# A change to a kernel

A Trainium2 kernel in raw Bass. Each change is traced through the code before it is run; then its result is given, and at the end why.

## The inputs

From the reference program:

~~~python
D_MODEL = 2048
BATCH = 1
SEQ = 256
DEPTH = 1
DEC_BATCH = 8
DEC_SEQ = 1
PAST_LEN = 2048
PAGE_SIZE = 128
NSA_HEADS = 16
NSA_KV_HEADS = 2
NSA_GROUP = NSA_HEADS // NSA_KV_HEADS
NSA_DH = 64
CMP_BLOCK = 32
CMP_STRIDE = 16
CMP_SPAN = CMP_BLOCK // CMP_STRIDE
CMP_HIDDEN = 64
SEL_BLOCK = 64
SEL_TOPK = 16
SEL_FORCE = 1.0e6
NSA_WINDOW = 512
DIL_PAIRS = ((128, 1), (512, 4), (2048, 16))
DIL_GROUPS = len(DIL_PAIRS)
DIL_HPG = 4
DIL_HEADS = DIL_GROUPS * DIL_HPG
DIL_DH = 128
ROPE_THETA = 500000.0
ROPE_FRACTION = 4
RMS_EPS = 1e-6
D_FF = ((8 * D_MODEL + 3 * 256 - 1) // (3 * 256)) * 256
Q_BLOCK = 128
NEG_INF = -1e30
NSA_Q_W = NSA_HEADS * NSA_DH
NSA_KV_W = 3 * 2 * NSA_KV_HEADS * NSA_DH
NSA_GATE_W = 3 * NSA_HEADS
DIL_QKV_W = 3 * DIL_HEADS * DIL_DH
MERGE_W = 2 * D_MODEL
PROJ_W = NSA_Q_W + NSA_KV_W + NSA_GATE_W + DIL_QKV_W + MERGE_W
DIL_OUT_W = DIL_HPG * DIL_DH
kernel_name = 'adaln_nsa_dilated_parallel_decoder_step'
~~~

The reference program's inputs, by name, type and shape:

~~~text
x_prompt: float32 [1, 256, 2048]
x_sample: float32 [8, 1, 2048]
cache_cmp_kv: float32 [1, 160, 128, 2, 2, 64]
cache_sel_kv: float32 [1, 160, 128, 2, 2, 64]
cache_win_kv: float32 [1, 8, 512, 2, 2, 64]
cache_dil1_kv: float32 [1, 8, 128, 2, 4, 128]
cache_dil2_kv: float32 [1, 8, 512, 2, 4, 128]
cache_dil3_kv: float32 [1, 8, 2048, 2, 4, 128]
page_table: int32 [8, 16]
c_prompt: float32 [1, 2048]
c_sample: float32 [8, 2048]
w_ada: float32 [1, 2048, 12288]
b_ada: float32 [1, 12288]
norm1_g: float32 [1, 2048]
w_in: float32 [1, 2048, 10544]
cmp_w1: float32 [1, 2, 32, 64, 64]
cmp_w2: float32 [1, 2, 64, 64]
cmp_pe: float32 [1, 2, 32, 64]
w_br_nsa: float32 [1, 1024, 2048]
w_br_dil: float32 [1, 512, 2048]
w_out: float32 [1, 2048, 2048]
norm2_g: float32 [1, 2048]
w_gate: float32 [1, 2048, 5632]
w_up: float32 [1, 2048, 5632]
w_down: float32 [1, 5632, 2048]
normf_g: float32 [2048]
~~~

## The kernel

This version passes the check below. Parts that the changes do not touch are left out, as marked.

~~~python
from contextlib import ExitStack
import numpy as np
import concourse.bass as bass
import concourse.mybir as mybir
from concourse.alu_op_type import AluOpType as ALU
F32 = mybir.dt.float32
F32R = mybir.dt.float32r
I32 = mybir.dt.int32
U32 = mybir.dt.uint32
ACT = mybir.ActivationFunctionType
AX = mybir.AxisListType
P = 128
D = 2048
KT = D // P
RD = 32
TP, B = 256, 8
# ... lines 17 to 26 left out
WIN = 512
DIL = ((128, 1), (512, 4), (2048, 16))
NG, HG, DD = 3, 4, 128
DHEADS = NG * HG
# ... lines 31 to 35 left out
C_MERGE = C_DIL + 3 * DHEADS * DD
PROJ_W = C_MERGE + 2 * D
CW = 256
SLOT = KT * CW
# ... lines 40 to 107 left out
class Signal:
    def __init__(self, sem, seen):
        self.sem, self.seen, self.marks, self.n = sem, seen, {}, 0
    def mark(self, *key, by=1):
        self.n += by
        if key:
            assert key not in self.marks, key
            self.marks[key] = self.n
        return self.sem, by
    def at(self, *key):
        if self.seen is None:
            return self.sem, 1
        return self.sem, self.seen[key]
# ... lines 121 to 137 left out
def program(nc, i_, o_, ctx, seen):
    signals = {}
    def sem(name):
        return ctx.enter_context(nc.semaphore(name))
# ... lines 142 to 144 left out
    WORDS = 53192
    mem_at = -(-nc.sbuf_base // 32) * 32
    mem = ctx.enter_context(nc.sbuf_tensor("mem", [P, WORDS], F32))
# ... lines 148 to 153 left out
    def part(words, at=None):
        a = top[0] if at is None else at
        if at is None:
            top[0] += -(-words // 8) * 8
        assert a + words <= WORDS, (a + words, WORDS)
        return mem[:, a:a + words]
# ... lines 160 to 166 left out
    ident, ones = const("ident"), const("ones")
# ... lines 168 to 183 left out
    def slot(s, k=KT, n=CW):
        a = ring0 + s * SLOT if s < 3 else fourth
        return piece(a, SLOT, F32)[:, 0:k * n].rearrange("p (k n) -> p k n", n=n)
# ... lines 187 to 241 left out
    late = mem[:, at0 + 1540:at0 + 2352]
# ... lines 243 to 246 left out
    qn = mem[:, at0:at0 + 384].rearrange("p (j r) -> p j r", r=RD)
    Pn = mem[:, at0 + 384:at0 + 768].rearrange("p (g h r) -> p g h r", g=NG, h=HG)
    oR = wide[:, 0:B * P].rearrange("p (b f) -> p b f", f=P)
    win = mem[:, at0:at0 + 1024].rearrange("p (u t f) -> p u t f", u=2, t=4)
    oRd = mem[:, at0 + 768:at0 + 768 + P]
    prod = mem[:, region + KT * T:region + (KT + 4) * T].rearrange("p (j t) -> p j t", t=T)
    xs8 = rstd[:, 0:B].unsqueeze(1)
    mT = mem[:, region:region + KT * T].rearrange("p (j t) -> p j t", t=T)
    fT = mem[:, region:region + FT * T].rearrange("p (j t) -> p j t", t=T)
    fourth = region + FT * T
    assert fourth + SLOT <= WORDS
    spare = fourth + SLOT
    dead_consts = CONST["cos_nsa"][0]
    def tiles_at(*runs):
# ... lines 261 to 270 stand in the diff
    m_low = tiles_at((region, KT))
    KD = FT // 4
    down_high = [spare, spare + KD * P, dead_consts, dead_consts + KD * P]
    f_high = tiles_at((hT0, 16), (oN0, 12), (spare + 2 * KD * P, 16))
# ... lines 275 to 282 left out
    c_rows = mem[:, region:region + D]
    c_silu = mem[:, region + D:region + 2 * D]
    x_tm = mem[:, region + 2 * D:region + 4 * D].rearrange("p (q f) -> p q f", q=QT)
    x_ts = mem[:, region + 4 * D:region + 5 * D]
    vec_rows = mem[:, region + 5 * D:region + 5 * D + 2 * P].rearrange("p (u f) -> p u f", u=2)
    assert region + 5 * D + 512 <= fourth
    ada_row = tmp.rearrange("p j t -> p (j t)")[:, 0:1024].rearrange("p (u n) -> p u n", u=2)
    y_tm, y_ts = x_tm, x_ts
    pages = ctx.enter_context(nc.sbuf_tensor("pages", [P, B], I32))
    runs = ctx.enter_context(nc.sbuf_tensor("runs", [P, B], U32))
    bank = [ctx.enter_context(nc.psum_tensor(f"bank{n}", [P, 512], F32)) for n in range(8)]
    const_loaded = sem("const_loaded")
    rows_loaded = sem("rows_loaded")
    loaded = [signal(f"slot{s}_loaded") for s in range(4)]
    pe_, act_, dve_ = signal("pe_step"), signal("act_step"), signal("dve_step")
# ... lines 298 to 306 left out
    caches_copied = signal("caches_copied")
    ada_in = [signal(f"ada_weights{s}_in") for s in range(4)]
# ... lines 309 to 314 left out
    ff_high, ff_low, ff_half = sem("ffn_high_parts"), sem("ffn_low_parts"), sem("ffn_halves_used")
    nf_sq, nf_used = sem("last_norm_squares"), sem("last_norm_squares_used")
    dn_high, dn_low, dn_half = sem("down_high_parts"), sem("down_low_parts"), sem("down_halves_used")
    dn_t, dn_kept = sem("down_products"), sem("down_kept")
    w_ld = {ph: [sem(f"{ph}_loaded{s}") for s in range(4)] for ph in ("merge", "wout", "ffn", "down")}
    w_ada, w_in, w_out = i_["w_ada"][0], i_["w_in"][0], i_["w_out"][0]
# ... lines 321 to 326 left out
    TILES = [("gate", 0)] + [(("k", "v")[j % 2], j // 2) for j in range(6)] + [("q", j) for j in range(8)] \
        + [(k, h) for k in ("dq", "dk", "dv") for h in range(DHEADS)]
    NT = len(TILES)
# ... lines 330 to 342 left out
    LASTN = NT - 1
    UNITS = [("n", qt, h) for h in range(H) for qt in range(QT)] + [("d", qt, h) for h in range(HG) for qt in range(QT)]
    NU = len(UNITS)
    def blocks(u):
# ... lines 347 to 353 left out
        return [(g * W + kb * P, P, tmV[:, kb, g * HG + h, :]) for g in range(NG) for kb in range(qt + 1)]
    block = ctx.enter_context(nc.Block())
    @block.sync
    def _(sp):
        sp.dma_start(c_all, i_["const"][:, 0:CONST_P]).then_inc(const_loaded, 16)
        sp.dma_start(c_rows[0:1, :], i_["c_prompt"]).then_inc(rows_loaded, 16)
        sp.dma_start(c_rows[1:1 + B, :], i_["c_sample"]).then_inc(rows_loaded, 16)
        sp.dma_start(vec_rows[0:96, 0, :], i_["b_ada"][0].rearrange("(j f) -> j f", f=P)).then_inc(rows_loaded, 16)
        for n, v in enumerate((i_["norm1_g"][0], i_["norm2_g"][0], i_["normf_g"])):
# ... lines 363 to 384 stand in the diff
                w1 = i_["cmp_w1"][0].rearrange("s (m l) d e -> (l d) s m e", l=2)
                for s in range(2):
                    for j in range(2):
                        sp.dma_start(w1p[:, s, :, j, :], w1[:, s, 8 * j:8 * j + 8, :]).then_inc(rows_loaded, 16)
# ... lines 389 to 400 stand in the diff
        sp.dma_start(before_c, i_["const"][:, before_at:eye_at]).then_inc(sample_const, 16)
        for u in range(5 * B):
            s, b, kind = u % 3, u % B, u // B
            flat = slot(s).rearrange("p k n -> p (k n)")
            if kind in (1, 2):
# ... lines 406 to 410 left out
                sp.dma_start(win[:, w], i_["cache_win_kv"][0, b].rearrange("(p t) s h d -> p t s (h d)", t=4)[:, :, kv])\
                    .then_inc(*win_in[w].mark("use", u, by=16))
            elif kind >= 3:
                sp.wait_ge(*pe_.at("used", u - 3))
                kv = kind - 3
                for g, (w, d) in enumerate(DIL):
                    src = i_[f"cache_dil{g + 1}_kv"][0, b].rearrange("(n r) s h d -> n r s (h d)", r=d)[:, 0, kv]
                    sp.dma_start(flat[:, g * 512:(g + 1) * 512], src)\
                        .then_inc(*loaded[s].mark(*(("use", u) if g == 2 else ()), by=16))
# ... lines 420 to 422 left out
        def merge_load(s, col):
            if s < 2:
                sp.dma_start(slot(s), rows(w_in, bass.ds(col, CW))).then_inc(w_ld["merge"][s], 16)
            else:
                sp.dma_start(slot(2)[:, 0:8, :], rows(w_bn, slice(0, CW))).then_inc(w_ld["merge"][2], 16)
                sp.dma_start(slot(2)[:, 8:12, :], rows(w_bd, slice(0, CW))).then_inc(w_ld["merge"][2], 16)
        for s in range(3):
            sp.wait_ge(*pe_.at("used", 5 * B - 1 - (5 * B - 1 - s) % 3))
            merge_load(s, (C_MERGE, C_MERGE + D, 0)[s])
        with sp.Fori(1, 8) as i:
            cols = [sp.snap(i * CW + C_MERGE), sp.snap(i * CW + (C_MERGE + D))]
# ... lines 434 to 437 left out
        for i in range(2):
            for s in range(4):
# ... lines 440 to 444 left out
                sp.dma_start(slot(s), rows(w_out, slice((4 * i + s) * CW, (4 * i + s + 1) * CW))).then_inc(w_ld["wout"][s], 16)
        for s in range(4):
            sp.wait_ge(wo_half, 10 + 2 * s)
            sp.dma_start(slot(s), rows((w_gate, w_up)[s % 2], bass.ds((s // 2) * CW, CW))).then_inc(w_ld["ffn"][s], 16)
        with sp.Fori(1, 11) as i:
            cols = [sp.snap(i * (2 * CW)), sp.snap(i * (2 * CW) + CW)]
            for s in range(4):
                sp.wait_ge(ff_half, i * 8 + (2 * s - 6))
                sp.dma_start(slot(s), rows((w_gate, w_up)[s % 2], bass.ds(cols[s // 2], CW)))\
                    .then_inc(w_ld["ffn"][s], 16)
        def down_load(s, col):
            sp.dma_start(slot(s, KD), w_down[s * KD * P:(s + 1) * KD * P, col].rearrange("(k p) n -> p k n", p=P))\
                .then_inc(w_ld["down"][s], 16)
        for s in range(4):
            sp.wait_ge(ff_half, 80 + 2 * s + 2)
            down_load(s, bass.ds(0, CW))
        with sp.Fori(1, 8) as i:
            col = sp.snap(i * CW)
            for s in range(4):
                sp.wait_ge(dn_half, i * 8 + (2 * s - 6))
                down_load(s, bass.ds(col, CW))
        for k in range(0, KT, 4):
            sp.wait_ge(*act_.at("y", k + 2))
            sp.wait_ge(*dve_.at("y", k + 3))
            cols = slice(k * P, (k + 4) * P)
            sp.dma_start(o_["y_prompt"][0].rearrange("(q p) f -> p q f", p=P)[:, :, cols], y_tm[:, :, cols])\
                .then_inc(*outs_stored.mark(by=16))
        sp.dma_start(o_["y_sample"].rearrange("b o f -> (b o) f"), y_ts[0:B, :]).then_inc(*outs_stored.mark("y", by=16))
        sp.wait_ge(*outs_stored.at("y"))
        sp.wait_ge(*caches_copied.at("all"))
# ... lines 475 to 477 left out
    @block.gpsimd
    def _(pool):
        def gathers(uses):
# ... lines 481 to 515 stand in the diff
        mm, turn = nc.tensor.matmul, nc.tensor.transpose
        pe.wait_ge(const_loaded, 16)
        pe.wait_ge(rows_loaded, 8 * 16)
        pe.wait_ge(*dve_.at("silu"))
        for k in range(KT):
            last = turn(bank[0][:, 9 * k:9 * k + 9], c_silu[0:9, k * P:(k + 1) * P], ident[0:9, 0:9])
        last.then_inc(*pe_.mark("siluT"))
        turn(bank[1][:, 0:96], vec_rows[0:96, 0, :], ident[0:96, 0:96])
        turn(bank[1][:, 96:144], vec_rows[0:48, 1, :], ident[0:48, 0:48]).then_inc(*pe_.mark("vecT"))
        for k in range(KT):
# ... lines 526 to 528 left out
            for q in range(QT):
                turn(z[:, q * P:(q + 1) * P], x_tm[:, q, k * P:(k + 1) * P], ident)
            turn(z[:, TP:T], x_ts[0:B, k * P:(k + 1) * P], ident[0:B, 0:B]).then_inc(*pe_.mark("xT", k))
        pe.wait_ge(*dve_.at("siluP"))
        pe.wait_ge(*dve_.at("vecT"))
        pe.wait_ge(*dve_.at("xT", KT - 1))
# ... lines 535 to 561 stand in the diff
        for k in range(KT):
            stat("n1", k)
        pe.wait_ge(*act_.at("h", "n1"))
        pe.wait_ge(*dve_.at("h", "n1"))
        def rope(n):
# ... lines 567 to 572 left out
            mm(bank[4 + n % 2][:, 0:T], const("rot_nsa" if kind in "kq" else "rot_dil"), tmp[:, n % 3, :],
# ... lines 574 to 577 left out
        def token_major(n):
# ... lines 579 to 583 left out
            for q in range(QT):
                turn(bank[6 + n % 2][:, q * P:(q + 1) * P], source(n)[:, q * P:(q + 1) * P], ident)
            turn(bank[6 + n % 2][0:B, TP:TP + P], source(n)[:, TP:T], ident).then_inc(*pe_.mark("tm", n))
        for n in range(NT + 2):
            if n < NT:
# ... lines 589 to 601 left out
                last.then_inc(*pe_.mark("acc", n))
            if n == 1:
# ... lines 604 to 606 left out
                turn(bank[6][0:B, 128:176], tmp[0:48, 0, TP:T], ident[0:48, 0:48]).then_inc(*pe_.mark("gateT"))
# ... lines 608 to 614 left out
        def compress_turns(tag, pairs, kTc, nt):
            for sh in range(4):
                for half in range(max(1, nt // 4)):
                    i = sh * max(1, nt // 4) + half
                    for t in range(min(nt, 4)):
                        tt = half * 4 + t
                        src = pairs[:, tt, sh * P:(sh + 1) * P]
# ... lines 622 to 654 left out
        pe.wait_ge(*dve_.at("roped", NT - DHEADS - 1))
        compress_turns("p", pairsP, kTcP, 1)
        compress("p", kTcP, 1)
        def scores(u):
# ... lines 659 to 662 left out
            if kind == "n":
                kv, g = h // G, h % G
                r = slice(kv * DH, (kv + 1) * DH)
                q = qK[r, g, qt * P:(qt + 1) * P]
                for br in range(2):
                    mm(bank[0][:, br * W:(br + 1) * W], q, kT[r, br + 1, 0:W], start=True, stop=True)
                mm(bank[1][:, 0:NBP], q, kcP[r, 0:NBP], start=True, stop=True).then_inc(*pe_.mark("s", u))
            else:
                for g in range(NG):
                    z = bank[0][:, g * W:(g + 1) * W] if g < 2 else bank[1][:, 0:W]
                    last = mm(z, dqk[:, g * HG + h, qt * P:(qt + 1) * P], dqk[:, DHEADS + g * HG + h, 0:W], start=True, stop=True)
                last.then_inc(*pe_.mark("s", u))
        def probs(u):
# ... lines 676 to 678 left out
            for n, (c, k, _) in enumerate(blocks(u)):
                last = turn(bank[2 + n // 4][0:k, (n % 4) * P:(n % 4 + 1) * P], E[:, u % 2, c:c + k], ident)
            last.then_inc(*pe_.mark("pt", u))
        def pv(u):
# ... lines 683 to 689 left out
            for n, (c, k, v) in enumerate(bl):
                last = mm(out, v, PT[0:k, n * P:(n + 1) * P], start=(n == 0), stop=(n == len(bl) - 1))
            last.then_inc(*pe_.mark("pv", u))
        pe.wait_ge(*act_.at("kvc", "p"))
        pe.wait_ge(*dve_.at("kvc", "p"))
        pe.wait_ge(*act_.at("tm", LASTN))
# ... lines 696 to 705 stand in the diff
        NX = 4 * B
        for x in range(NX + 2):
            if x < NX:
                b, kv, eighth = x // 4, x % 4 // 2, x % 2
                if x % 4 == 0:
                    pe.wait_ge(*pages_in[b % 3].at("use", b))
                for half, e in enumerate((act_, dve_)):
                    if x >= 2:
                        pe.wait_ge(*e.at("cx", x - 2))
                    for t in range(4):
                        last = turn(bank[4 + 2 * (x % 2) + half][:, t * P:(t + 1) * P],
                                    slot(b % 3)[:, 8 * eighth + 4 * half + t, kv * P:(kv + 1) * P], ident)
# ... lines 718 to 720 left out
            if x >= 2 and x % 2 == 0:
# ... lines 722 to 724 left out
                for sh in (2 * kv, 2 * kv + 1):
                    for l in range(8):
                        last = mm(bank[b % 2][:, sh * P:(sh + 1) * P], w1p[:, kv, l, :, :].rearrange("p j e -> p (j e)"),
                                  KS[:, sh * 1024 + l * P:sh * 1024 + (l + 1) * P], start=(l == 0), stop=(l == 7))
                last.then_inc(*pe_.mark("hid" if kv else "hx", b))
            if x >= 5 and (x - 5) % 4 == 0 and (x - 5) // 4 < B:
# ... lines 731 to 733 left out
                for h in range(2):
                    mm(bank[2][h * 64:(h + 1) * 64, 0:NBS], w2[0:64, 0, :], gl[:, h, 0:NBS], start=True, stop=True)
                for h in range(2):
                    last = mm(bank[2][0:NBS, P + h * 64:P + (h + 1) * 64], gl[:, 2 + h, 0:NBS], w2[0:64, 1, :], start=True, stop=True)
                last.then_inc(*pe_.mark("kvc", b))
            if x >= 6 and (x - 6) % 4 == 0 and (x - 6) // 4 < B - 1:
                b = (x - 6) // 4
                pe.wait_ge(*act_.at("kvc", b))
                mm(bank[3][:, 0:NBS], qbd[:, b, :], kcS[:, 0:NBS], start=(b == 0), stop=(b == B - 1)).then_inc(*pe_.mark("cs", b))
        b = B - 1
        pe.wait_ge(*act_.at("kvc", b))
        mm(bank[3][:, 0:NBS], qbd[:, b, :], kcS[:, 0:NBS], start=False, stop=True).then_inc(*pe_.mark("cs", b))
        pe.wait_ge(*dve_.at("cp"))
        mm(bank[0][0:H, 0:NBS], const("group"), pcmp[:, 0:NBS], start=True, stop=True).then_inc(*pe_.mark("imp"))
        pe.wait_ge(*dve_.at("cpg"))
        turn(bank[1][0:NBS, 0:P], pcmp[:, 0:NBS], ident).then_inc(*pe_.mark("cpt"))
        pe.wait_ge(*dve_.at("sel"))
        mm(bank[0][:, 256:256 + NSEL], const("spread")[0:H, :], sel[0:H, 0, :], start=True, stop=True).then_inc(*pe_.mark("spread"))
# ... lines 752 to 797 left out
        for b in range(B):
# ... lines 799 to 809 left out
            mm(out, ptc[0:NBS, rows_b], vcS[0:NBS, b, :], start=False, stop=True).then_inc(*pe_.mark("pvS", b))
# ... lines 811 to 866 left out
        turn(bank[1][:, 0:RD], oRd[0:RD, :], ident[0:RD, 0:RD]).then_inc(*pe_.mark("oTd"))
# ... lines 868 to 919 left out
        def ffn(i, first):
            for s in range(4):
# ... lines 922 to 926 left out
                for f in range(2):
                    pe.wait_ge(ff_low, i * 8 + (2 * s + f + 1))
                    split_products(bank[2 * s + f][:, 0:T], slot_at(s), ffn_high[(2 * s + f) % 4], f, KT, h_high, h_low,
                                   True, True, "h_low" if first and s == f == 0 else None).then_inc(ff_half, 1)
# ... lines 931 to 933 left out
        def down(i, u, first, very_first=False):
            if not first:
                pe.wait_ge(dn_kept, i * 4 + (2 * u - 2))
            for s in range(4):
                for f in range(2):
                    pe.wait_ge(dn_low, i * 16 + (8 * u + 2 * s + f + 1))
                    split_products(bank[2 * u + f][:, 0:T], slot_at(s), down_high[(2 * s + f) % 4], f, KD,
                                   f_high[s * KD:(s + 1) * KD], f_low[s * KD:(s + 1) * KD], s == 0, s == 3,
                                   f"f_low{s}" if very_first and f == 0 else None).then_inc(dn_half, 1)
        def last_stat(i, u, start=False, stop=False):
            for f in range(2):
                pe.wait_ge(nf_sq, i * 4 + (2 * u + f + 1))
                mm(bank[7][:, 0:T], ones, tmp[:, 2 * u + f, :], start=(start and f == 0), stop=(stop and f == 1)).then_inc(nf_used, 1)
# ... lines 947 to 955 left out
        for k in range(KT):
# ... lines 957 to 960 left out
            for q in range(QT):
                turn(z[:, q * P:(q + 1) * P], hT[:, k, q * P:(q + 1) * P], ident)
            turn(z[0:B, TP:TP + P], hT[:, k, TP:T], ident).then_inc(*pe_.mark("y", k))
# ... lines 964 to 970 left out
    def _(act):
        A, cp = nc.scalar.activation, nc.scalar.copy
        act.wait_ge(rows_loaded, 8 * 16)
        A(c_silu[0:9, :], c_rows[0:9, :], ACT.Sigmoid).then_inc(*act_.mark("sig"))
# ... lines 975 to 985 stand in the diff
            if gate is None:
                return
            for k in range(KT):
                act.wait_ge(*dve_.at("hs", tag, k))
                A(hT[:, k, 0:TP], hT[:, k, 0:TP], ACT.Identity, bias=modT[:, gate * KT + k, 0:1])\
                    .then_inc(*act_.mark(*(("h", tag) if k == KT - 1 else ("h", tag, k))))
        def weights_high(n):
            act.wait_ge(*proj_in[n % 4].at("proj", n))
# ... lines 994 to 1000 stand in the diff
        act.wait_ge(*dve_.at("h", "n1"))
        for k in range(KT):
            act.wait_ge(*(act_.at("h", "n1", k) if k < KT - 1 else act_.at("h", "n1")))
            cp(half_tile(n1_high[k]), hT[:, k, :]).then_inc(*act_.mark("n1_high", k))
        tiles = dict(enumerate(TILES))
        stores = [0, 0]
        def tm(n):
# ... lines 1008 to 1013 left out
            if kind in "kv":
                dst, row = tmN[:, :, 2 * j + (kind == "v"), :], 2 * j + (kind == "v")
            elif kind == "dv":
                dst, row = tmV[:, :, j, :], 6 + DHEADS + j
            else:
# ... lines 1019 to 1021 left out
                dst, row = stage[:, u, :, (j % 2) * P:(j % 2 + 1) * P], 6 + j
            cp(dst, zq).then_inc(*act_.mark())
            cp(tmS[0:B, row, :], z[0:B, TP:TP + P]).then_inc(*act_.mark("tm", n))
            if kind == "dk" and j % 2:
                u, g, hh = (j // 2) % 2, j // HG, (j % HG) - 1
                act.wait_ge(*act_.last())
                o = o_[f"p_dil{g + 1}"][0, 0]
                if g == 0:
                    act.dma_start(o[:, 0, hh:hh + 2, :].rearrange("t h d -> t (h d)"), stage[:, u, 1, :])\
                        .then_inc(*stage_stored[u].mark(by=16))
                else:
                    act.dma_start(o[:, 0, hh:hh + 2, :].rearrange("(q p) h d -> p q (h d)", p=P), stage[:, u, :, :])\
                        .then_inc(*stage_stored[u].mark(*(("last",) if j >= DHEADS - 4 else ()), by=16))
            if kind == "v":
                act.wait_ge(*act_.last())
                name = ("cmp", "sel", "win")[j]
                act.dma_start(o_["p_" + name][0, 0].rearrange("(q p) s h d -> p q (s h d)", p=P),
                              tmN[:, :, 2 * j:2 * j + 2, :].rearrange("p q j f -> p q (j f)"))\
                    .then_inc(*(cmp_stored.mark("p_cmp", by=16) if j == 0 else rows_stored.mark(by=16)))
                dst = o_["s_" + name][0, :, 0] if j < 2 else o_["s_win"][0, :, WIN - 1]
                act.dma_start(dst.rearrange("b s h d -> b (s h d)"),
                              tmS[0:B, 2 * j:2 * j + 2, :].rearrange("p j f -> p (j f)")).then_inc(*rows_stored.mark(by=16))
            if kind == "dv" and j % HG == HG - 1:
# ... lines 1045 to 1047 left out
                if g == 0:
                    act.dma_start(o.rearrange("t h d -> t (h d)"), tmV[:, 1, 0:HG, :].rearrange("p j f -> p (j f)"))\
                        .then_inc(*rows_stored.mark(by=16))
                else:
                    act.dma_start(o.rearrange("(q p) h d -> p q (h d)", p=P),
                                  tmV[:, :, g * HG:(g + 1) * HG, :].rearrange("p q j f -> p q (j f)"))\
                        .then_inc(*rows_stored.mark(by=16))
                for kv in range(2):
                    r = 6 + kv * DHEADS + g * HG
                    act.dma_start(o_[f"s_dil{g + 1}"][0, :, DIL[g][0] - 1, kv].rearrange("b h d -> b (h d)"),
                                  tmS[0:B, r:r + HG, :].rearrange("p j f -> p (j f)"))\
                        .then_inc(*rows_stored.mark(*(("all",) if (g, kv) == (NG - 1, 1) else ()), by=16))
        for n in range(NT + 2):
            if n < NT:
                act.wait_ge(*pe_.at("acc", n))
# ... lines 1063 to 1073 left out
                cp(tmp[0:m, n % 3, :], bank[n % 4][0:m, 0:T]).then_inc(*act_.mark("raw", n))
# ... lines 1075 to 1085 left out
        def compress(tag, kTc, nt, kc):
            per = max(1, nt // 4)
            for i in range(0, 4 * per, 2):
# ... lines 1089 to 1091 left out
                cp(kTc[:, sh, half * 512:half * 512 + w], bank[4 + i % 2][:, 0:w]).then_inc(*act_.mark("ctr", tag, i))
# ... lines 1093 to 1100 left out
            cp(kc, bank[1][:, 0:nb]).then_inc(*act_.mark("kvc", tag))
# ... lines 1102 to 1104 left out
        cp(peb[0:64, :], bank[3][0:64, 0:2]).then_inc(*act_.mark("peb"))
        compress("p", kTcP, 1, kcP[:, 0:NBP])
        def pt_copy(u):
# ... lines 1108 to 1119 left out
            for n, (o, s) in enumerate(marks):
                cp(o, s).then_inc(*act_.mark(*(("pt", u) if n == len(marks) - 1 else ())))
        def o_copy(u):
# ... lines 1123 to 1125 left out
            if kind == "n":
                r = slice((h % 2) * DH, (h % 2 + 1) * DH)
                cp(oN[r, h // 2, qt * P:(qt + 1) * P], z[r, 0:P]).then_inc(*act_.mark("o", u))
# ... lines 1129 to 1134 stand in the diff
                act.wait_ge(*dve_.at("nm", u))
                e = E[:, u % 2, :]
                if kind == "n":
# ... lines 1138 to 1143 left out
                    A(e[:, 0:3 * W], e[:, 0:3 * W], ACT.Exp, bias=small[:, 8 * (u % 2):8 * (u % 2) + 1], scale=SC_D,
                      accum_out=small[:, 16 + 8 * (u % 2):17 + 8 * (u % 2)]).then_inc(*act_.mark("e", u))
            if 1 <= u <= NU:
                pt_copy(u - 1)
            if u >= 2:
                o_copy(u - 2)
        act.wait_ge(*dve_.at("sample_q"))
        NX = 4 * B
        for x in range(NX + 3):
            if x < NX:
                act.wait_ge(*pe_.at("cx", x, 0))
                for h, l in PARTS:
                    cp(pair_columns(x, 0, h, l), turned_tokens(x, 0, h, l)).then_inc(*act_.mark(*(("cx", x) if (h, l) == (1, 1) else ())))
            if x >= 4 and x % 4 == 0:
                b = x // 4 - 1
                act.wait_ge(*pe_.at("hid", b))
                cp(cbsh[0:64].rearrange("p (j n) -> p j n", j=4)[:, :, 0:NBS],
# ... lines 1161 to 1164 left out
            if x >= 5 and x % 4 == 1:
                b = x // 4 - 1
                act.wait_ge(*pe_.at("kvc", b))
                cp(kcS[:, 0:NBS], bank[2][:, 0:NBS]).then_inc(*act_.mark())
                cp(vcS[0:NBS, b, :], bank[2][0:NBS, P:2 * P]).then_inc(*act_.mark("kvc", b))
# ... lines 1170 to 1173 left out
        cp(ptc[0:NBS, :], bank[1][0:NBS, 0:P]).then_inc(*act_.mark("cpt"))
        for y in range(0, 5 * B, 2):
            act.wait_ge(*pe_.at("ky", y))
            cp(KS[:, (y % 8) * 512:(y % 8 + 1) * 512], bank[4 + y % 3][:, :]).then_inc(*act_.mark("ky", y))
        act.wait_ge(*dve_.at("sm"))
        for br, (a, z) in enumerate(((0, 2056), (2056, 2576))):
            A(SS[:, a:z], SS[:, a:z], ACT.Exp, bias=small[:, 10 + br:11 + br], scale=SC_N,
              accum_out=small[:, 12 + br:13 + br]).then_inc(*act_.mark(*(("se",) if br else ())))
        for i in (0, 2, 4):
            act.wait_ge(*pe_.at("spt", i))
            cp(PTn[:, 4 * i:4 * i + 4, :].rearrange("p j r -> p (j r)"), bank[5 + i % 3][:, :]).then_inc(*act_.mark("pt", "s", i))
        act.wait_ge(*pe_.at("pvS", B - 1))
        for n in range(2):
            cp(oR[0:H, 4 * n:4 * n + 4, :].rearrange("p b f -> p (b f)"), bank[n][0:H, :]).then_inc(*act_.mark())
# ... lines 1188 to 1194 left out
        for z in range(0, NG * B, 2):
            act.wait_ge(*pe_.at("kz", z))
            cp(KS[:, (z % 8) * 512:(z % 8 + 1) * 512], bank[5 + z % 3][:, :]).then_inc(*act_.mark("kz", z))
# ... lines 1198 to 1204 left out
        cp(oRd[0:RD, :], bank[0][0:RD, 0:P]).then_inc(*act_.mark("oRd"))
        act.wait_ge(*pe_.at("oTd"))
        cp(oD[:, :, TP:T], bank[1][:, 0:RD].rearrange("p (b h) -> p h b", b=B)).then_inc(*act_.mark("oD"))
        def high(a, buffer, f, k_tiles, done):
            raw = piece(a, SLOT, F32)[:, 0:k_tiles * CW].rearrange("p (k n) -> p k n", n=CW)[:, :, f * P:(f + 1) * P]
            cp(half_chunk(buffer, k_tiles), raw).then_inc(done, 1)
# ... lines 1211 to 1216 left out
        def merge(i, first):
            for s in range(3):
                act.wait_ge(w_ld["merge"][s], i * (32 if s == 2 else 16) + (32 if s == 2 else 16))
                for f in range(2):
# ... lines 1221 to 1224 left out
                    if first and n in (0, 2):
                        for k in range(KT) if n == 0 else range(KT, KT + 12):
                            cp(half_tile(x_high[k]), xs[k]).then_inc(*act_.mark("x_high", k))
                if s == 0 and not first:
                    act.wait_ge(mg_half, i * 6)
                    act.dma_start(slot(2)[:, 0:8, :], rows(w_bn, bass.ds(i * CW, CW))).then_inc(w_ld["merge"][2], 16)
                    act.dma_start(slot(2)[:, 8:12, :], rows(w_bd, bass.ds(i * CW, CW))).then_inc(w_ld["merge"][2], 16)
# ... lines 1232 to 1241 left out
        for n in range(16):
# ... lines 1243 to 1250 left out
            if n == 0:
                act.wait_ge(mg_half, 48)
                for k in range(KT):
                    act.wait_ge(mg_kept, k + 1)
                    cp(half_tile(x_high[k]), mT[:, k, :]).then_inc(*act_.mark("m_high", k))
# ... lines 1256 to 1262 left out
        for k in range(KT):
            act.wait_ge(*(act_.at("h", "n2", k) if k < KT - 1 else act_.at("h", "n2")))
            act.wait_ge(*dve_.at("h", "n2"))
            cp(half_tile(h_high[k]), hT[:, k, :]).then_inc(*act_.mark("h_high", k))
        def ffn(i, first):
            for s in range(4):
                act.wait_ge(w_ld["ffn"][s], i * 16 + 16)
                for f in range(2):
# ... lines 1271 to 1273 left out
                    if not first or n >= 4:
                        act.wait_ge(ff_half, i * 8 + (n - 3))
# ... lines 1276 to 1279 left out
                for f in range(2):
                    act.wait_ge(ff_half, i * 8 + (2 * g + f + 1))
# ... lines 1282 to 1287 left out
        def down(i, u, very_first=False):
            for s in range(4):
                act.wait_ge(w_ld["down"][s], i * 32 + (16 * u + 16))
                for f in range(2):
                    n = 2 * s + f
                    if not very_first or n >= 4:
                        act.wait_ge(dn_half, i * 16 + (8 * u + n - 3))
                    high(slot_at(s), down_high[n % 4], f, KD, dn_high)
                    if very_first and f == 0:
                        for k in range(KD):
                            cp(half_tile(f_high[s * KD + k]), fT[:, s * KD + k, :]).then_inc(*act_.mark(f"f_high{s}", k))
        act.wait_ge(ff_half, 88)
# ... lines 1300 to 1306 left out
        for k in range(0, KT, 2):
            act.wait_ge(*pe_.at("y", k))
            z = bank[k % 8]
            cp(y_tm[:, :, k * P:(k + 1) * P], z[:, 0:TP].rearrange("p (q f) -> p q f", q=QT)).then_inc(*act_.mark())
            cp(y_ts[0:B, k * P:(k + 1) * P], z[0:B, TP:TP + P]).then_inc(*act_.mark("y", k))
    @block.vector
    def _(dve):
# ... lines 1314 to 1317 left out
        v.memset(siluP, 0.0).then_inc(*dve_.mark("siluP_clear"))
# ... lines 1319 to 1325 left out
        v.tensor_copy(siluP[:, :, 0:9], bank[0][:, 0:KT * 9].rearrange("p (k c) -> p k c", c=9)).then_inc(*dve_.mark("siluP"))
        for k in range(1, KT, 2):
            dve.wait_ge(*pe_.at("xT", k))
# ... lines 1329 to 1342 stand in the diff
            if k >= 4:
                dve.wait_ge(*pe_.at("sq", tag, k - 4))
            v.tensor_tensor(tmp[:, k % 4, :], xT[:, k, :], xT[:, k, :], ALU.mult).then_inc(*dve_.mark("sq", tag, k))
        def norm(tag, g, shift):
# ... lines 1347 to 1353 left out
            v.tensor_scalar(rstd, bank[7][:, 0:T], 1.0 / D, EPS, ALU.mult, ALU.add).then_inc(*dve_.mark("ms", tag))
# ... lines 1355 to 1383 left out
        for n in range(NT):
# ... lines 1385 to 1408 left out
            else:
                dst = {"k": lambda: kT[:, j, :], "dq": lambda: dqk[:, j, :], "dk": lambda: dqk[:, DHEADS + j, :]}[kind]()
                v.tensor_tensor(dst, rt[:, 0, :], rt[:, 1, :], ALU.add).then_inc(*dve_.mark("roped", n))
# ... lines 1412 to 1435 left out
        v.scalar_tensor_tensor(out=runs[:], in0=pages[:], scalar=8.0, in1=const("part8").broadcast_to([P, B]),
                               op0=ALU.mult, op1=ALU.add).then_inc(*dve_.mark("runs"))
        dve.wait_ge(*pe_.at("acc", NT - 1))
# ... lines 1439 to 1441 left out
        for u in range(NU):
# ... lines 1443 to 1474 left out
            else:
# ... lines 1476 to 1480 left out
                dve.wait_ge(*dve_.last())
                link(v.tensor_tensor(mx[:, 0:1], mx[:, 0:1], mx[:, 1:2], ALU.max))
                v.tensor_scalar(nm[:, 0:1], mx[:, 0:1], -SC_D, None, ALU.mult).then_inc(*dve_.mark("nm", u))
# ... lines 1484 to 1489 stand in the diff
        v.memset(qbd, 0.0).then_inc(*dve_.mark())
        v.memset(imp[0:H, :], 0.0).then_inc(*dve_.mark())
        link(v.memset(qfull, 0.0))
        q16 = qfull.rearrange("p (b h) -> p b h", h=H)
        for kv in range(2):
            r = slice(kv * DH, (kv + 1) * DH)
# ... lines 1496 to 1524 left out
        v.tensor_scalar(pcmp[:, 0:NBS], pcmp[:, 0:NBS], small[:, 2:3], None, ALU.mult).then_inc(*dve_.mark("cp"))
# ... lines 1526 to 1537 left out
        before = const("before")[0:H].rearrange("p (j i) -> p j i", i=NSEL)
# ... lines 1539 to 1570 left out
        v.tensor_scalar(SS[:, 2056:2576], SS[:, 2056:2576], small[:, 13:14], None, ALU.mult).then_inc(*dve_.mark("sp"))
# ... lines 1572 to 1678 left out
        def hidden(i, g):
            dve.wait_ge(ff_half, i * 8 + (2 * g + 4))
# ... lines 1681 to 1710 left out
        def down_residual(c, kept_before, squares_before=True):
            i, u = c
            dve.wait_ge(dn_half, i * 16 + (8 * u + 8))
# ... lines 1714 to 1722 left out
        def down(i, u, before, kept_before=True, very_first=False, squares_before=True):
# ... lines 1724 to 1749 left out
def kernel(**inputs):
# ... lines 1751 to 1753 left out
    for _ in range(2):
# ... lines 1755 to 1757 left out
        ins["const"] = nc.dram_tensor("in_const", (P, CONST_W), F32, kind="ExternalInput").ap()
# ... lines 1759 to 1765 left out
~~~

## The check

Each version is built for the chip and then run in the instruction-level simulator with its race detector on. The run must end, and the outputs must be finite and agree with the reference within bounds. A version can fail by a data race, a semaphore race, a deadlock, NaN or inf, wrong values, a read of memory that it has not written, or a refusal by the build. The simulator fills memory that was never written with NaN and refuses most reads of bytes that still belong to an earlier tile.

## Change 1, to the kernel above

~~~diff
--- before.py
+++ after.py
@@ -261,10 +261,16 @@
         return [a + j * T for a, n in runs for j in range(n)]
     ffn_high = [spare, spare + 2048, spare + 4096 + 4 * T, dead_consts]
     h_high = tiles_at((oN0, 12), (spare + 4096, 4))
-    siluP = mem[:, spare:spare + KT * 32].rearrange("p (k c) -> p k c", c=32)
+    siluP = part(KT * 32).rearrange("p (k c) -> p k c", c=32)
     ADA_PARTS, ADA_K = 6, 2
     ADA_STEPS = KT // ADA_K
     NA = ADA_PARTS * ADA_STEPS
+    ADA_FIRST = 2
+    NA1 = ADA_FIRST * ADA_STEPS
+    def ada_slot(a):
+        return a % 4 if a < NA1 else (a - NA1) % 3
+    def ada_banks(part_):
+        return (bank[part_ % 2], bank[2 + part_ % 2]) if part_ < ADA_FIRST else (bank[6], bank[7])
     merge_high, wout_high = ffn_high[0:3], ffn_high[3:] + ffn_high[0:3]
     x_high = tiles_at((region + (KT + 4) * T, 24), (spare + 4096, 4))
     x_low = tiles_at((hT0, KT), (oN0, 12))
@@ -363,22 +369,24 @@
             sp.dma_start(vec_rows[KT * n:KT * (n + 1), 1, :], v.rearrange("(j f) -> j f", f=P)).then_inc(rows_loaded, 16)
         sp.dma_start(x_tm, i_["x_prompt"][0].rearrange("(q p) f -> p q f", p=P)).then_inc(rows_loaded, 16)
         sp.dma_start(x_ts[0:B, :], i_["x_sample"].rearrange("b o f -> (b o) f")).then_inc(rows_loaded, 16)
-        for a in range(NA):
+        def ada_load(a):
             part_, step = a // ADA_STEPS, a % ADA_STEPS
+            sp.dma_start(slot(ada_slot(a), ADA_K, D),
+                         w_ada[step * ADA_K * P:(step + 1) * ADA_K * P, part_ * D:(part_ + 1) * D].rearrange("(k p) n -> p k n", p=P))\
+                .then_inc(*ada_in[ada_slot(a)].mark("w", a, by=16))
+        for a in range(NA1):
             if a >= 4:
                 sp.wait_ge(*pe_.at("ada", a - 4))
-            sp.dma_start(slot(a % 4, ADA_K, D),
-                         w_ada[step * ADA_K * P:(step + 1) * ADA_K * P, part_ * D:(part_ + 1) * D].rearrange("(k p) n -> p k n", p=P))\
-                .then_inc(*ada_in[a % 4].mark("w", a, by=16))
+            ada_load(a)
         for c, (col, n) in enumerate(CHUNKS):
             if c < 4:
-                sp.wait_ge(*pe_.at("ada", NA - 4 + c // 2))
+                sp.wait_ge(*pe_.at("ada", NA1 - 4 + c // 2))
             else:
                 sp.wait_ge(*pe_.at("acc", c - 4))
             sp.dma_start(chunk_piece(chunk_low(c), c, F32), rows(w_in, slice(col, col + n))).then_inc(*proj_in[c % 4].mark("proj", c, by=16))
             if c == 3:
                 sp.wait_ge(*dve_.at("x_in"))
-                sp.wait_ge(*pe_.at("ada", NA - 1))
+                sp.wait_ge(*pe_.at("ada", NA1 - 1))
                 for j in range(8):
                     sp.dma_start(pages[j:P:8, :], i_["page_table"].rearrange("b n -> n b"),
                                  allow_slow_non_contiguous=True).then_inc(pages_loaded, 16)
@@ -389,12 +397,18 @@
                 sp.dma_start(w2[0:64], i_["cmp_w2"][0].rearrange("s e d -> e s d")).then_inc(rows_loaded, 16)
                 sp.dma_start(peT[:, 0:32], i_["cmp_pe"][0].rearrange("s (m l) d -> (l d) (s m)", l=2),
                              allow_slow_non_contiguous=True).then_inc(rows_loaded, 16)
+        sp.wait_ge(*pe_.at("acc", NT - 1))
+        for a in range(NA1, NA1 + 3):
+            ada_load(a)
         sp.wait_ge(*pe_.at("tm", LASTN))
         sp.wait_ge(*cmp_stored.at("p_cmp"))
         for l in range(2):
             sp.dma_start(pairsP[:, 0, :].rearrange("p (j l d) -> p j l d", j=4, l=2)[:, :, l, :],
                          o_["p_cmp"][0, 0].rearrange("(n l) s h d -> n l (s h) d", l=2)[:, l])\
                 .then_inc(*pairs_loaded.mark(*(("p",) if l else ()), by=16))
+        for a in range(NA1 + 3, NA):
+            sp.wait_ge(*pe_.at("ada", a - 3))
+            ada_load(a)
         sp.wait_ge(*dve_.at("sample_q"))
         before_at, eye_at = CONST["before"][0], CONST["eye"][0]
         sp.dma_start(c_sample, i_["const"][:, CONST_P:before_at]).then_inc(sample_const, 16)
@@ -481,35 +495,38 @@
             for u in uses:
                 s, b = u % 3, u % B
                 if u < 3:
-                    pool.wait_ge(*pe_.at("acc", NT - 1))
+                    pool.wait_ge(*pe_.at("ada", (NA - 2, NA - 1, NA - 3)[u]))
                 else:
                     pool.wait_ge(*pe_.at("used", u - 3))
                 flat = slot(s).rearrange("p k n -> p (k n)")
                 src = i_[("cache_cmp_kv", "cache_sel_kv")[min(u // B, 1)]][0].rearrange("n (j t) s h d -> (n j) (t s h d)", j=8)
                 pool.indirect_dma_start(flat, None, src, bass.IndirectOffsetOnAxis(runs[:, b:b + 1], 0))\
                     .then_inc(*pages_in[s].mark("use", u, by=16))
-        for name, n in (("dil3", 2048), ("dil2", 512), ("dil1", 128), ("win", WIN)):
+        def copies(name, n, c, parts=1):
             src, dst = i_[f"cache_{name}_kv"][0], o_[f"s_{name}"][0]
+            f = "t s h d -> (t s h d)"
+            a, z = src[c, 1:n].rearrange(f), dst[c, 0:n - 1].rearrange(f)
+            a, z = a.rearrange("(q n) -> q n", q=16), z.rearrange("(q n) -> q n", q=16)
+            w = a.shape[1] // parts
+            return [(z[:, i * w:(i + 1) * w], a[:, i * w:(i + 1) * w]) for i in range(parts)]
+        for c in range(B // 2):
+            for eighth, (z, a) in enumerate(copies("dil3", 2048, c, 8)):
+                pool.wait_ge(*pe_.at("acc", 3 + (8 * c + eighth) * (NT - 4) // 32))
+                pool.dma_start(z, a).then_inc(*caches_copied.mark(by=16))
+        pool.wait_ge(*dve_.at("runs"))
+        gathers(range(3 * B))
+        for c in range(B // 2, B):
+            for eighth, (z, a) in enumerate(copies("dil3", 2048, c, 8)):
+                pool.wait_ge(ff_half, 2 + (8 * (c - B // 2) + eighth) * 84 // 32)
+                pool.dma_start(z, a).then_inc(*caches_copied.mark(by=16))
+        for c in range(B):
+            for z, a in copies("dil2", 512, c):
+                pool.wait_ge(dn_half, 1 + 7 * c)
+                pool.dma_start(z, a).then_inc(*caches_copied.mark(by=16))
+        for name, n in (("dil1", 128), ("win", WIN)):
             for c in range(B):
-                if (name, c) == ("dil3", B // 2):
-                    pool.wait_ge(*dve_.at("runs"))
-                    gathers(range(3))
-                if (name, c) == ("dil2", 0):
-                    gathers(range(3, 3 * B))
-                if name == "dil2":
-                    pool.wait_ge(ff_half, 4 + 8 * c)
-                f = "t s h d -> (t s h d)"
-                a, z = src[c, 1:n].rearrange(f), dst[c, 0:n - 1].rearrange(f)
-                a, z = a.rearrange("(q n) -> q n", q=16), z.rearrange("(q n) -> q n", q=16)
-                parts = 8 if name == "dil3" else 1
-                w = (n - 1) * 2 * HG * DD // 16 // parts if name == "dil3" else None
-                for eighth in range(parts):
-                    if name == "dil3" and c < B // 2:
-                        pool.wait_ge(*pe_.at("acc", 3 + (8 * c + eighth) * (NT - 4) // 32))
-                    elif name == "dil3":
-                        pool.wait_ge(*pe_.at("s", (8 * (c - B // 2) + eighth) * NU // 36))
-                    cols = slice(eighth * w, (eighth + 1) * w) if w else slice(None)
-                    pool.dma_start(z[:, cols], a[:, cols])\
+                for z, a in copies(name, n, c):
+                    pool.dma_start(z, a)\
                         .then_inc(*caches_copied.mark(*(("all",) if (name, c) == ("win", B - 1) else ()), by=16))
     @block.tensor
     def _(pe):
@@ -535,27 +552,27 @@
         pe.wait_ge(*act_.at("xT", KT - 2))
         def ada(a):
             part_, step = a // ADA_STEPS, a % ADA_STEPS
-            if step == 0 and part_ >= 2:
-                pe.wait_ge(*act_.at("ada_row", part_ - 2))
-            pe.wait_ge(*ada_in[a % 4].at("w", a))
+            if step == 0 and part_ > ADA_FIRST:
+                pe.wait_ge(*act_.at("ada_row", part_ - 1))
+            pe.wait_ge(*ada_in[ada_slot(a)].at("w", a))
             for k in range(ADA_K):
                 for j in range(4):
-                    last = mm(bank[part_ % 2][32 * j:32 * j + 32, :], siluP[:, step * ADA_K + k, :],
-                              slot(a % 4, ADA_K, D)[:, k, j * 512:(j + 1) * 512],
+                    last = mm(ada_banks(part_)[0][32 * j:32 * j + 32, :], siluP[:, step * ADA_K + k, :],
+                              slot(ada_slot(a), ADA_K, D)[:, k, j * 512:(j + 1) * 512],
                               start=(step == k == 0), stop=(step == ADA_STEPS - 1 and k == ADA_K - 1))
             last.then_inc(*pe_.mark("ada", a))
         def ada_turn(part_):
             pe.wait_ge(*act_.at("ada_row", part_))
-            if part_ >= 2:
-                pe.wait_ge(*dve_.at("mod", part_ - 2))
+            if part_ > ADA_FIRST:
+                pe.wait_ge(*dve_.at("mod", part_ - 1))
             for f in range(4):
-                last = turn(bank[2 + part_ % 2][:, f * P:(f + 1) * P], ada_row[:, part_ % 2, f * P:(f + 1) * P], ident)
+                last = turn(ada_banks(part_)[1][:, f * P:(f + 1) * P], ada_row[:, part_ % 2, f * P:(f + 1) * P], ident)
             last.then_inc(*pe_.mark("ada_turn", part_))
-        for a in range(NA):
+        for a in range(NA1):
             ada(a)
             if a >= ADA_STEPS and a % ADA_STEPS == 1:
                 ada_turn(a // ADA_STEPS - 1)
-        ada_turn(ADA_PARTS - 1)
+        ada_turn(ADA_FIRST - 1)
         def stat(tag, k):
             pe.wait_ge(*dve_.at("sq", tag, k))
             mm(bank[7][:, 0:T], ones, tmp[:, k % 4, :], start=(k == 0), stop=(k == KT - 1)).then_inc(*pe_.mark("sq", tag, k))
@@ -696,10 +713,14 @@
         for u in range(NU + 2):
             if u < NU:
                 scores(u)
+            if NA1 + u < NA:
+                ada(NA1 + u)
             if 1 <= u <= NU:
                 probs(u - 1)
             if u >= 2:
                 pv(u - 2)
+            if u >= ADA_STEPS + 1 and u % ADA_STEPS == 1 and u <= NA - NA1 + 1:
+                ada_turn(ADA_FIRST + u // ADA_STEPS - 1)
         pe.wait_ge(sample_const, 32)
         pe.wait_ge(*act_.at("o", NU - 1))
         pe.wait_ge(*dve_.at("sample_q"))
@@ -975,11 +996,13 @@
         for k in range(0, KT, 2):
             act.wait_ge(*pe_.at("xT", k))
             cp(xT[:, k, :], bank[2 + k % 4][:, 0:T]).then_inc(*act_.mark("xT", k))
-        for part_ in range(ADA_PARTS):
+        def ada_out(part_):
             act.wait_ge(*pe_.at("ada", (part_ + 1) * ADA_STEPS - 1))
             if part_ >= 2:
                 act.wait_ge(*pe_.at("ada_turn", part_ - 2))
-            cp(ada_row[:, part_ % 2, :], bank[part_ % 2][:, :]).then_inc(*act_.mark("ada_row", part_))
+            cp(ada_row[:, part_ % 2, :], ada_banks(part_)[0][:, :]).then_inc(*act_.mark("ada_row", part_))
+        for part_ in range(ADA_FIRST):
+            ada_out(part_)
         def norm(tag, gate):
             act.wait_ge(*dve_.at("ms", tag))
             A(rstd, rstd, ACT.Sqrt).then_inc(*act_.mark("root", tag))
@@ -994,7 +1017,7 @@
             if n >= 2:
                 act.wait_ge(*pe_.at("acc", n - 2))
             cp(chunk_piece(chunk_high(n), n, F32R), chunk_piece(chunk_low(n), n, F32)).then_inc(*act_.mark("w_high", n))
-        act.wait_ge(*pe_.at("ada", NA - 1))
+        act.wait_ge(*pe_.at("ada", NA1 - 1))
         weights_high(0)
         weights_high(1)
         norm("n1", 0)
@@ -1129,6 +1152,8 @@
             else:
                 cp(oD[:, h, qt * P:(qt + 1) * P], z[:, 0:P]).then_inc(*act_.mark("o", u))
         for u in range(NU + 2):
+            if u >= ADA_STEPS and u % ADA_STEPS == 0 and u <= NA - NA1:
+                ada_out(ADA_FIRST + u // ADA_STEPS - 1)
             if u < NU:
                 kind, qt, h = UNITS[u]
                 W = P * (qt + 1)
@@ -1329,14 +1354,16 @@
             v.tensor_copy(xT[:, k, :], bank[2 + k % 4][:, 0:T]).then_inc(*dve_.mark("xT", k))
         dve_.marks["x_in",] = dve_.n
         dve.wait_ge(*dve_.at("vecT"))
-        for part_ in range(ADA_PARTS):
+        def ada_mod(part_):
             j16 = slice(part_ * KT, (part_ + 1) * KT)
             dve.wait_ge(*pe_.at("ada_turn", part_))
             v.tensor_tensor(modT[:, j16, :].rearrange("p (j f) c -> p j f c", f=4),
-                            bank[2 + part_ % 2][:, :].rearrange("p (f j c) -> p j f c", f=4, j=4)[:, :, :, 0:9],
+                            ada_banks(part_)[1][:, :].rearrange("p (f j c) -> p j f c", f=4, j=4)[:, :, :, 0:9],
                             biasT[:, j16].rearrange("p (j f) -> p j f", f=4).unsqueeze(3).broadcast_to([P, 4, 4, 9]), ALU.add)\
                 .then_inc(*dve_.mark("mod", part_))
-        dve.wait_ge(*dve_.at("mod", ADA_PARTS - 1))
+        for part_ in range(ADA_FIRST):
+            ada_mod(part_)
+        dve.wait_ge(*dve_.at("mod", ADA_FIRST - 1))
         dve.wait_ge(*act_.at("xT", KT - 2))
         dve.wait_ge(*dve_.at("xT", KT - 1))
         def square(tag, k):
@@ -1484,6 +1511,8 @@
                 dve.wait_ge(*act_.at("e", u))
                 link(v.reciprocal(den[:, 0:1], den[:, 0:1]))
                 v.tensor_scalar(e[:, 0:3 * W], e[:, 0:3 * W], den[:, 0:1], None, ALU.mult).then_inc(*dve_.mark("p", u))
+            if u >= ADA_STEPS + 2 and u % ADA_STEPS == 2 and u <= NA - NA1 + 2:
+                ada_mod(ADA_FIRST + u // ADA_STEPS - 1)
         dve.wait_ge(*pe_.at("pv", NU - 1))
         dve.wait_ge(*rows_stored.at("all"))
         dve.wait_ge(*cmp_stored.at("p_cmp"))
~~~

### Trace

1. Hunks in order.
 - Layout: `siluP` moves from `spare` to `part(KT * 32)`, 512 words. New: `ADA_FIRST = 2`, `NA1`, `ada_slot`, `ada_banks`.
 - sync: `ada_load`; first loop is `range(NA1)`; waits use `NA1`; three loads follow `acc NT-1`, the rest follow the pairs load.
 - gpsimd: `copies`; first three gathers wait on `ada`; second-half dil3 copies wait on `ff_half`, dil2 on `dn_half`.
 - tensor: `ada` and `ada_turn` on banks 0 to 3, then 6 and 7; both join the unit loop.
 - scalar and vector: `ada_out` and `ada_mod` split the same way.

2. Constants. `ADA_STEPS` = 16 / 2 = 8, NA = 48, NA1 = 16. NT = 1 + 6 + 8 + 36 = 51. UNITS has 16 × 2 + 4 × 2 = 40 entries. The tensor loop runs u = 0..41, the vector loop 0..39. `ada(16 + u)` runs for u = 0..31, so all 32 deferred steps are issued.

3. Do turn, copy and add cover parts 2 to 5 once each? `ada_out` fires at u = 8, 16, 24, 32 for parts 2, 3, 4, 5. `ada_turn` fires at u = 9, 17, 25, 33 for the same parts. `ada_mod` fires at u = 10, 18, 26, 34, all below 40. No part is skipped.

4. Can the cross-engine waits cycle? On TensorE at u = 8, `ada(24)` has step 0, part 3, and waits for `ada_row 2`. ScalarE issues that at the start of u = 8, after its u = 7 work: `nm 7`, `pt_copy(6)` and `o_copy(5)`. TensorE issued scores(7), probs(6) and pv(5) in its u = 7 trip. `ada_out(2)` needs `ada 23`, also from u = 7. `ada_mod(2)` at the end of vector u = 10 needs the turn issued at u = 9. `ada_turn(3)` at u = 17 needs `mod 2`, from u = 10. At the last group, `ada_mod(5)` at u = 34 needs the turn of u = 33. Each dependency points backward.

5. SP supply. `ada_load` 16, 17, 18 go to slots 0, 1, 2 after `acc 50`, the wait the old gathers used for the same slots. Load 19 waits for `ada 16`, slot 0. Load 47 waits for `ada 44`; (47-16)%3 = 1 and (44-16)%3 = 1. Between 18 and 19 SP waits for `tm LASTN` and `p_cmp`, both produced before the unit loop, and issues the pairs loads that the prompt compression needs. No circular wait appears. The page on DMA in the Trainium skill warns that two in-flight DMAs sharing a semaphore can satisfy a wait early; here each `ada_in` slot has one load in flight, because the next follows the matmul that waited for the earlier full 16.

6. First phase. Chunks 0 to 3 wait for `ada` 12, 12, 13, 13; 12 % 4 = 0 and 13 % 4 = 1, the residues of the former 44 and 45. `weights_high` and the later small loads wait for `ada 15`, the last first-phase slot use. `ada_turn(0)` occurs at a = 9, `ada_turn(1)` after the loop. No wait between them is needed, since parts 0 and 1 use banks 2 and 3; those banks' earlier x transposes are covered by the xT waits.

7. Gather handoff: indices 46, 47, 45 give (30, 31, 29) % 3 = 0, 1, 2. These are the last users of slots 0, 1, 2, so the Pool DMA cannot overwrite weights still being read.

8. PSUM banks 6 and 7. Before the loop, TensorE waits for `act_.at("tm", LASTN)`. Printed unit work uses banks 0 and 1 for scores and 2 upward for probability transposes, at most six blocks in the dilated case, hence 2 and 3. The `pv` output bank is left out. Within the new work, bank 6 is rewritten only after `ada_row part-1`, and bank 7 only after `mod part-1`. Sample transposes at x = 1 return to 6 and 7, after TensorE's `dve_.at("sample_q")`, which follows the last `ada_mod` on VectorE. Accumulation starts only at `step == k == 0`. The four matmuls write distinct quadrants, and the Trainium skill's PSUM page states that groups in different quadrants are independent, so these starts do not clear one another.

9. `ada_row` aliases `tmp`. Is rope data still live? Its first deferred write at scalar u = 8 follows `nm 7`, which depends on `s 7`, itself behind the rope matmuls on TensorE and the VectorE rope reads. The halves alternate, and `ada_out(4)` waits for `ada_turn(2)`. In the first phase VectorE waits for `mod 1` before squares overwrite `tmp`; that add followed turn 1. Other aliases of `tmp` during units are not printed.

10. Late data. `norm("n1", 0)` needs shift part 0 and scale part 1, now both formed before it. Parts 2 to 5 are used beyond `sample_q`; the cumulative VectorE counter covers `mod 5`. `biasT` must remain intact to u = 34; its storage is left out, although the same `vecT` turn carries the norm weights needed later.

11. `siluP`: the clear and the copy both write the new name, and TensorE still waits for `siluP`. Its 512 words come from `top[0]`. Whether that point is above live overlays, and whether the sum meets WORDS = 53192, rests on unprinted allocations. The move gives the buffer its own allocation rather than the later-reused `spare`; the total cannot be formed.

12. Pool. dil3 width is 2047 × 1024 / 16 = 131008; eighths are 16376, exact. `ff_half` thresholds end at 2 + 31 × 84 // 32 = 83, below 88. `dn_half` thresholds end at 1 + 49 = 50, below 8 × 8 = 64. Both semaphores grow monotonically in the printed code. Gathers precede these waits, so the sample stage does not depend on the FFN. The `all` mark remains on the final win copy.

13. Weighing. No printed line yields a certain fault. The residual risks are `siluP`'s address and `biasT`'s lifetime, both hidden. The riskiest visible access is the rewrite of bank 6 by `ada(24)`, closed by `pe.wait_ge(*act_.at("ada_row", part_ - 1))`. The forecast is a pass.

Verdict before the run: it passes the check (chance of passing: 76 in 100).

### Result

The version passed the check. It also gave the right result on a Trainium2 chip.

## Why change 1 passed

A near version deadlocked:

~~~text
DeadlockException: Deadlock detected!
simulate(): machine quiescent with 5 timeline(s) still parked — deadlock:
  Core 0: ACT waits for PE, PE waits for ACT.
  The program has branches, so an instruction said to be still to come may never run.
  Core 0: ACT is stuck at I-10819 (EventSemaphore, just before kernel.py:1144): pe_step (Sem106) is 207 and must be >= 209. PE I-4208 (Matmult, kernel.py:560) would add 1, but comes 8 instructions after I-4200, where PE is stuck; 412 more instructions would add to it.
[cut]
~~~

From that version to this one:

~~~diff
--- before.py
+++ after.py
@@ -1153,4 +1153,6 @@
                 cp(oD[:, h, qt * P:(qt + 1) * P], z[:, 0:P]).then_inc(*act_.mark("o", u))
         for u in range(NU + 2):
+            if u >= ADA_STEPS and u % ADA_STEPS == 0 and u <= NA - NA1:
+                ada_out(ADA_FIRST + u // ADA_STEPS - 1)
             if u < NU:
                 kind, qt, h = UNITS[u]
@@ -1171,6 +1173,4 @@
             if u >= 2:
                 o_copy(u - 2)
-            if u >= ADA_STEPS and u % ADA_STEPS == 0 and u <= NA - NA1:
-                ada_out(ADA_FIRST + u // ADA_STEPS - 1)
         act.wait_ge(*dve_.at("sample_q"))
         NX = 4 * B
~~~

The place most easily broken is where `ada_out` stands inside ScalarE's unit trip. On TensorE, `ada(NA1 + u)` comes after `scores(u)` and before `probs(u - 1)`. At u = 8 it is `ada(24)`, which opens part 3 and stops at `pe.wait_ge(*act_.at("ada_row", part_ - 1))`, for `ada_row` 2. This version places `ada_out(ADA_FIRST + u // ADA_STEPS - 1)` first in ScalarE's u = 8 trip. It needs nothing later than `ada` 23, issued in TensorE's u = 7 trip, so `ada_row` 2 arrives without `probs(7)`.

The near version put the same call after `pt_copy(u - 1)`. There `pt_copy(7)` needs the mark of `probs(7)`, which stands behind `ada(24)`, which needs `ada_row` 2, which stood behind `pt_copy(7)`. The message shows ACT and PE waiting on each other, with `pe_step` 207 against 209. I-4208, the `Matmult`, would make 208, consistent with the `ada(24)` mark, and `probs(7)` would make 209. The message names neither unit nor part, so that pairing is likely. The rule comes from the code: each engine's stream is taken in order, so a wait must not stand ahead of the work its partner needs to satisfy it.

The trace in hindsight. The forecast was right. Step 4 decided it: it set `ada_out(2)` at the start of ScalarE's u = 8, needing nothing later than `ada 23` from u = 7, which breaks the cycle seen in the near version. Step 13 ranked the bank 6 rewrite as riskiest, and its closing wait is one side of that cycle. Steps 8 to 11 rested partly on left-out lines: the `pv` bank, other uses of `tmp`, the readers of `modT`, the place of `biasT`, and the total for `siluP`. The passing run settles those doubts for this version.

To carry over. When work is interleaved into loops on two engines that wait on each other, place each new wait and each new producer within its trip, and check that neither stands behind something the other still owes.
